# A change to a kernel

A Trainium2 kernel in raw Bass. Each change is traced through the code before it is run; then its result is given, and at the end why.

## The inputs

From the reference program:

~~~python
D_MODEL = 1024
BATCH = 1
SEQ = 256
DEPTH = 2
HEAD_DIM = 64
A_HEADS = 4
IDX_HEADS = 8
IDX_DIM = 64
DSA_TOPK_MAX = 256
DSA_IDX_SCALE = (IDX_HEADS ** -0.5) * (IDX_DIM ** -0.5)
B_HEADS = 4
MOBA_BLOCK = 256
MOBA_TOPK = 3
MOBA_Q_CHUNK = 64
C_HEADS = 8
Q_BLOCK = 128
D_FF = 2816
ROPE_THETA = 10000.0
RMS_EPS = 1e-6
A_WIDTH = A_HEADS * HEAD_DIM
B_WIDTH = B_HEADS * HEAD_DIM
C_WIDTH = C_HEADS * HEAD_DIM
MIX_WIDTH = A_WIDTH + B_WIDTH + C_WIDTH
IN_SIZES = (A_WIDTH, HEAD_DIM, HEAD_DIM, IDX_HEADS * IDX_DIM, IDX_DIM, IDX_HEADS,
            B_WIDTH, B_WIDTH, B_WIDTH,
            C_WIDTH, C_WIDTH, C_WIDTH, C_HEADS, C_WIDTH)
IN_WIDTH = sum(IN_SIZES)
CTX_LEN = 256
GRID_W = 64
N_EVEN = (DEPTH + 1) // 2
N_ODD = DEPTH // 2
EPS = 1e-6
ML_HEADS = 4
ML_DQK = 128
ML_DV = 128
ML_CHUNK = 64
ML_QK_W = ML_HEADS * ML_DQK
ML_W = ML_HEADS * ML_DV
ML_GATES = 4 * ML_HEADS
GLA_HEADS = 4
GLA_DK = 64
GLA_DV = 128
GLA_LR = 16
GLA_TAU = 16.0
GLA_CHUNK = 32
RW_HEAD = 64
def setup_inputs(seed=0):
    out = dict(first_inputs(seed))
    for name, value in second_inputs(seed + 1).items():
        if name != "x":
            out[name + "_2"] = value
    return out
def setup_inputs(seed=0):
    import zlib
    import numpy as np
    out = dict(_drawn_inputs(seed))
    spreads = {}
    factors = {'a_q_norm': 5.354,
     'a_k_norm': 4.771,
     'b_q_norm': 5.813,
     'b_k_norm': 6.247,
     'c_q_norm': 5.351,
     'c_k_norm': 4.983,
     'norm_g_2': 3.111,
     'ffn_conv_b_2': 8.0,
     'ev_conv_b_2': 200.0,
     'ev_gla_b_2': 5.902,
     'ev_head_g_2': 113.06,
     'rw_w1_2': 176.774,
     'rw_w2_2': 172.854,
     'rw_a0_2': 5.859,
     'rw_a1_2': 5.848,
     'rw_a2_2': 5.867,
     'rw_w0_2': 3.816}
    for name, (base, spread) in spreads.items():
        noise = np.random.default_rng([zlib.crc32(name.encode()), seed]).standard_normal(out[name].shape)
        drawn = base * np.exp(spread * noise) if base else spread * noise
        out[name] = jnp.asarray(drawn.astype(out[name].dtype))
    for name, factor in factors.items():
        out[name] = (out[name] * factor).astype(out[name].dtype)
    return out
~~~

## The kernel

This version passes the check below. Parts that the changes do not touch are left out, as marked.

~~~python
from contextlib import ExitStack
from collections import namedtuple
import numpy as np
import concourse.bass as bass
from concourse import mybir
F32 = mybir.dt.float32
F32R = mybir.dt.float32r
ALU = mybir.AluOpType
ACT = mybir.ActivationFunctionType
AX = mybir.AxisListType
E05 = float(np.exp(np.float64(-0.5)))
WS = 2048
# ... lines 13 to 15 left out
WHIGH = RING + NSLOT * WS
# ... lines 17 to 42 left out
        self.eng, self.step, self.steps, self.before = eng, step, 0, None
# ... lines 44 to 54 left out
class Vector(Line):
    def tt(self, o, a, b, op, then=None):
        self.turn()
        self.done(self.eng.tensor_tensor(o, a, b, op), then)
    def tsc(self, o, a, s1, s2, op0, op1, then=None):
        self.turn()
        if op1 is None:
            self.done(self.eng.tensor_scalar(o, a, s1, None, op0), then)
        else:
            self.done(self.eng.tensor_scalar(o, a, s1, s2, op0, op1), then)
    def stt(self, o, a, s, b, op0, op1, then=None):
        self.turn()
        self.done(self.eng.scalar_tensor_tensor(out=o, in0=a, scalar=s, in1=b, op0=op0, op1=op1), then)
    def copy(self, o, i, then=None):
        self.turn()
        self.done(self.eng.tensor_copy(o, i), then)
    def red(self, o, i, op, then=None):
        self.turn()
        self.done(self.eng.tensor_reduce(o, i, AX.X, op), then)
    def peak(self, o, i, then=None):
        self.turn()
        self.done(self.eng.tensor_reduce(o, i, AX.X, ALU.max, negate=True), then)
    def recip(self, o, i, then=None):
        self.turn()
        self.done(self.eng.reciprocal(o, i), then)
# ... lines 80 to 92 left out
    def act(self, o, i, f, then=None, bias=0.0, scale=1.0, total=None):
        self.turn()
        if total is None:
            self.done(self.eng.activation(o, i, f, bias=bias, scale=scale), then)
        else:
            self.done(self.eng.activation(o, i, f, bias=bias, scale=scale, accum_out=total), then)
    def copy(self, o, i, then=None, scale=1.0):
        self.turn()
        self.done(self.eng.activation(o, i, ACT.Copy, scale=scale), then)
class Pool(Line):
    def tt(self, o, a, b, op, then=None):
        self.turn()
        self.done(self.eng.tensor_tensor(o, a, b, op), then)
class Tensor:
    def __init__(self, eng):
        self.eng, self.taken = eng, [()] * 8
    def bank(self, b, *taken_by):
        for tick in self.taken[b]:
            self.eng.wait_ge(*tick)
        self.taken[b] = taken_by
    def mm(self, o, l, r, a, z, then=None):
        ins = self.eng.matmul(o, l, r, start=a, stop=z)
        if then is not None:
            ins.then_inc(*then.of.next(then.key))
    def tr(self, o, i, ident, then=None):
# ... lines 118 to 120 left out
def bc(ap, n):
    return ap.unsqueeze(2).to_broadcast([ap.shape[0], ap.shape[1], n])
# ... lines 123 to 198 left out
def program(nc, dr, out):
    ctx = ExitStack()
    with ctx:
# ... lines 202 to 205 left out
        def signal(name, keys):
            return Signal(sem(name), keys)
# ... lines 208 to 211 left out
        def bank(i):
            return psum[:, i, :]
# ... lines 214 to 218 left out
        small = sb("small", [128, 256])
# ... lines 220 to 222 left out
        SLAB = 43264
# ... lines 224 to 235 left out
        wide = at("wide", [128, SLAB - WHIGH], WHIGH)
# ... lines 237 to 244 left out
        ident = C("ident")
# ... lines 246 to 261 left out
        w_free = signal("w_free", [key for key, _, _ in plan])
# ... lines 263 to 265 left out
        for key, _, _ in plan:
# ... lines 267 to 274 left out
        def landed(key):
            return slot_in[slot_of[key]], slot_load[key]
        def raw(key):
            return ring[:, slot_of[key], 0:width[key]]
# ... lines 279 to 288 left out
        def split_act(A, key):
# ... lines 290 to 292 left out
            se.wait_ge(*landed(key))
# ... lines 294 to 306 left out
        def mms(T, specs, then=None):
            for n, (o, l, r, a, z) in enumerate(specs):
                T.mm(o, l, r, a, z, then if n == len(specs) - 1 else None)
        def trs(T, specs, then=None):
            for n, (o, i) in enumerate(specs):
                T.tr(o, i, ident, then if n == len(specs) - 1 else None)
# ... lines 313 to 346 left out
        XMAT = [wide[:, 4096 * (1 + i):4096 * (2 + i)] for i in range(2)]
        XT = wide[:, 25856:29952].rearrange("p (k t) -> p k t", k=8)
        x_whole = wide[:, 8192:10240].rearrange("p (k t) -> p k t", k=8)
        ntmp = sb("ntmp", [128, 256])
# ... lines 351 to 473 left out
        def ffn_pe(T, i):
# ... lines 475 to 480 left out
            for f in range(22):
                key = ("gu", i, f)
                te.wait_ge(*(w_lo[key] if is_split(key) else landed(key)))
# ... lines 484 to 717 left out
        TWO = range(2)
# ... lines 719 to 741 left out
        HEADS = ([("a", i, 4 + i // 2, i % 2, 19, V0) for i in range(4)]
# ... lines 743 to 782 left out
        def mod_pe(T, l, n, g):
            place, spad, _ = spare_of(l, n)
# ... lines 785 to 789 left out
            T.eng.wait_ge(*landed(key))
# ... lines 791 to 794 left out
        def mod_turn_pe(T, l, n):
            _, _, mrow = spare_of(l, n)
# ... lines 797 to 812 left out
        def mod_vectors(D, l, n):
            place, spad, _ = spare_of(l, n)
# ... lines 815 to 930 left out
        def scores_pe(T, l, it):
# ... lines 932 to 940 left out
            for a, hd in enumerate(heads):
                _, _, qi, half, ki, _ = HEADS[hd]
# ... lines 943 to 1246 left out
        def gate_of(q):
# ... lines 1248 to 1252 left out
            elif q[0] == "e":
                y, scr = YO[:, 0:2] if q[-1] else YO[:, 2:4], arena[:, 10256:10768]
            else:
                y, scr = RYO, wide[:, 20480:20992]
# ... lines 1257 to 1263 left out
        def gate_squares(A, q, n):
            dst, y, col, w, scr, sm, b = gate_of(q)
            if n:
                A.act(small[:, 216:217], ident[:, 0:1], ACT.Sqrt)
# ... lines 1268 to 1271 left out
        def gate_root(A, q):
            sm = gate_of(q)[5]
            A.eng.wait_ge(*gm_ok[q])
            A.act(sm[:, 8:10], sm[:, 8:10], ACT.Sqrt, gr_ok(q))
        def gate_pe(T, q):
            dst, y, col, w, scr, sm, b = gate_of(q)
            T.eng.wait_ge(*md_ok[1 if q[0] == "r" or q[1] == 5 else 0, 1 if q[0] == "c" else 0])
            for n in TWO:
                T.bank(b + n, gd_ok[q, n])
                for k in range(4):
                    T.mm(bank(b + n)[:, 128 * k:128 * k + 128], mD[:, col, 4 * n + k, w:w + 1].to_broadcast([128, 128]),
                         ident, True, True, gb_mm((q, n)) if k == 3 else None)
# ... lines 1284 to 1290 left out
        def gates_dve(D, qs):
            for q in qs:
                sm = gate_of(q)[5]
                D.eng.wait_ge(*gs_ok[q, 1])
                D.stt(sm[:, 4:6], sm[:, 0:2], 1e-6, sm[:, 2:4], ALU.add, ALU.add)
                D.recip(sm[:, 8:10], sm[:, 4:6], gm_ok(q))
                gate_mult(D, q, 1)
            for q in qs:
                dst, y, col, w, scr, sm, b = gate_of(q)
                D.eng.wait_ge(*gr_ok[q])
                for n in TWO:
                    for j in TWO:
                        d = dst[:, j, 512 * n:512 * n + 512]
                        D.stt(d, y[:, j, 512 * n:512 * n + 512], sm[:, 8 + j:9 + j], d, ALU.mult, ALU.add,
                              ga_ok((q, n)) if j else None)
        FOUR = range(4)
# ... lines 1307 to 1315 left out
        LA = wide[:, 2048 * SLOTS[0]:2048 * SLOTS[0] + 2048].rearrange("p (b n) -> p b n", b=4)
        MPF = [wide[:, 2048 * i:2048 * i + 2048] for i in SLOTS[1:]]
        LS1, LS2 = [x.rearrange("p (b n) -> p b n", b=4) for x in MPF]
        MPT = [x.rearrange("p (k t) -> p k t", k=4) for x in MPF]
        RM = [wide[:, 6144 + 512 * i:6656 + 512 * i] for i in TWO]
        GEXA, GEXB, GDX, GQTA, GQTB, GKTA, GKTB, GKZ, GATA, GATB, GQB, GKBT, CMT = [
            wide[:, 7168 + 512 * i:7680 + 512 * i] for i in range(13)]
        GEX, GQT, GKT, GAT = (GEXA, GEXB), (GQTA, GQTB), (GKTA, GKTB), (GATA, GATB)
        GSS = wide[:, 13824:14208]
# ... lines 1325 to 1334 left out
        SUMS = small[:, 0:32].rearrange("p (b h) -> p b h", h=8)
        ORD = ({0: 0, 1: 1, 2: 2, 3: 3}, {1: 0, 0: 1, 3: 2, 2: 3})
        DIAG = (C("U"), C("L"))
        bl = small[:, 64:68]
# ... lines 1339 to 1345 left out
        et_a = signal("et_a", [(n, tb) for n in FOUR for tb in FOUR])
        et_d = signal("et_d", FOUR)
        la_mm, la_ok = [signal(n, FOUR) for n in ("la_mm", "la_ok")]
# ... lines 1349 to 1392 left out
        def before_of(z, tb):
            return [kb for kb in FOUR if ORD[z][kb] <= ORD[z][tb]]
# ... lines 1395 to 1406 left out
        def ev_pe(T):
# ... lines 1408 to 1428 left out
            for n in range(5):
                w = 512 if n < 4 else 16
                for g in TWO:
# ... lines 1432 to 1434 left out
                    for tb in FOUR:
# ... lines 1436 to 1438 left out
                        c = slice(128 * tb, 128 * tb + 128)
                        for k in FOUR:
# ... lines 1441 to 1451 left out
            for tb in FOUR:
# ... lines 1453 to 1458 left out
            for k in range(8):
                T.bank(k, yl_ok[k])
                te.wait_ge(*yn_ok[k])
                trs(T, [(bank(k)[:, 128 * tb:128 * tb + 128], Y8[:, tb, 128 * k:128 * k + 128]) for tb in FOUR], yt_mm(k))
            for k in range(8):
                te.wait_ge(*yl_ok[k])
            for n in TWO:
                for g in TWO:
# ... lines 1467 to 1469 left out
                    for tb in FOUR:
# ... lines 1471 to 1473 left out
                        c = slice(128 * tb, 128 * tb + 128)
                        for k in FOUR:
# ... lines 1476 to 1484 left out
        def mlstm_pe(T):
            te = T.eng
            for t in range(4):
                for z in [x for x in TWO if t == x]:
# ... lines 1489 to 1492 left out
                    for tb in FOUR:
# ... lines 1494 to 1499 left out
                    for tb in FOUR:
                        T.mm(bank(6)[0:4, 128 * tb:128 * tb + 128], MG[:, tb, 8 * z:8 * z + 4], ident, True, True,
# ... lines 1502 to 1511 left out
            for j, ph in STEPS:
                if j < 8 and ph == 0:
                    hd, z, _ = stage_of(j)
# ... lines 1515 to 1517 left out
                    T.mm(bank(5), ident[0:4, hd:hd + 1].to_broadcast([4, 128]), RM[z][0:4, :], True, True, ml_mm(("bm", j)))
# ... lines 1519 to 1527 left out
                if 0 < j < 9 and ph == 3:
                    p = j - 1
                    hd, z, _ = stage_of(p)
# ... lines 1531 to 1541 left out
        def gates_turned(T, z, what):
# ... lines 1543 to 1552 left out
            trs(T, [(bank(b)[:, 4 * tb:4 * tb + 4], src[0:4, 128 * tb:128 * tb + 128]) for tb in FOUR], row_mm((z, what)))
        def mlstm_act(A):
# ... lines 1555 to 1561 left out
            for j, ph in STEPS:
# ... lines 1563 to 1579 left out
                if j % 2 and j < 9 and ph == 3:
                    p = j - 1
                    se.wait_ge(*ml_d["r", p])
                    for tb in FOUR:
# ... lines 1584 to 1596 left out
        def mlstm_dve(D):
            ve = D.eng
            for t in range(4):
                for z in [x for x in TWO if t == x + 1]:
# ... lines 1601 to 1603 left out
                    D.tsc(RM[z][0:4, :], RM[z][0:4, :], -1.0, None, ALU.mult, None, row_d((z, "neg")))
                for z in [x for x in TWO if t == x]:
# ... lines 1606 to 1608 left out
                    D.tt(RG[z][0:4, :], bank(6)[0:4, :], RB[z][0:4, :], ALU.subtract, row_d((z, "g")))
# ... lines 1610 to 1617 left out
            for j, ph in STEPS:
                if j < 8 and ph == 0:
# ... lines 1620 to 1622 left out
                    D.stt(ED.rearrange("p (b t) -> p b t", b=4), bm(STRICT[j % 2], 4), -1e30,
                          bank(5).rearrange("p (b t) -> p b t", b=4), ALU.mult, ALU.add, ml_d(("e", j)))
                if 0 < j < 9 and ph < 3:
# ... lines 1626 to 1628 left out
                    for n in ((0,), (1,), (2, 3))[ph]:
# ... lines 1630 to 1632 left out
                        D.stt(e, bank(6 + n % 2)[:, lo:hi], 128 ** -0.5, e, ALU.mult, ALU.mult, ml_d(("p", p, n)))
                if 0 < j < 9 and ph == 3:
                    p = j - 1
                    hd, z, _ = stage_of(p)
# ... lines 1637 to 1642 left out
                    D.stt(dn[:, 4:8], dn[:, 0:4], -1.0, dn[:, 0:4], ALU.mult, ALU.max)
                    D.tt(dn[:, 4:8], dn[:, 4:8], em[:, 16 * z + hd:16 * z + 16:4], ALU.max)
                    D.recip(dn[:, 8:12], dn[:, 4:8], None if z else ml_d(("r", p)))
                    for tb in FOUR if z else ():
                        y = Y8[:, tb, 128 * hd:128 * hd + 128]
                        D.stt(y, bank(6 + tb // 2)[:, 256 * (tb % 2):256 * (tb % 2) + 128], dn[:, 8 + tb:9 + tb], y,
                              ALU.mult, ALU.add, ml_d(("y", p)) if tb == 3 else None)
                if j > 1 and j % 2 and ph == 1:
                    hd = j // 2 - 1
                    ve.wait_ge(*ml_a["sq", hd])
                    D.red(SUMS[:, :, hd], q8[:, hd, :].rearrange("p (b d) -> p b d", b=4), ALU.add, ml_d(("rd", hd)))
# ... lines 1654 to 1662 left out
        def gla_pe(T):
            te = T.eng
            for t in TICKS:
                if t < 28:
# ... lines 1667 to 1670 left out
                    for c in FOUR:
                        T.mm(bank(0)[:, 128 * c:128 * c + 128], LA[:, c, 256 * z + 128 * hp:256 * z + 128 * hp + 128], w,
                             True, True, gl_mm(("dx", t)) if c == 3 else None)
                for u in unit_at(t, 10):
                    z, v0 = u // 2, 256 * (u % 2)
                    te.wait_ge(*gl_d["st", u])
                    for a in TWO:
                        te.wait_ge(*gl_a["hi", u, a])
                        T.bank(3 + a, gl_d["y", u, a] if z else gl_a["y", u])
                        for n, c in enumerate(chunk_order(z)):
                            s = slice(128 * c, 128 * c + 128)
                            T.mm(bank(3 + a)[:, s], GAT[a][:, s], GV[:, c, v0 + 128 * a:v0 + 128 * a + 128], n == 0, False)
                    for n, c in list(enumerate(chunk_order(z)))[1:]:
                        s = slice(128 * c, 128 * c + 128)
                        for a in TWO:
                            r = slice(64 * a, 64 * a + 64)
                            T.mm(bank(3 + a)[:, s], GQB[r, s], GSS[r, 128 * n - 128:128 * n], False, False,
                                 gl_mm(("os", u)) if n == 3 and a else None)
                for u in unit_at(t, 11):
                    v0 = 256 * (u % 2)
                    te.wait_ge(*gl_d["cm", u])
                    for a in TWO:
                        for c in FOUR:
                            for g in FOUR:
                                r = slice(32 * g, 32 * g + 32)
# ... lines 1696 to 1711 left out
        def scores(T, i):
# ... lines 1713 to 1716 left out
            rows = [slice(64 * a, 64 * a + 64) for a in TWO]
            if kind == "ek":
                te.wait_ge(*gl_d["kt", i])
                T.bank(2, gl_a["kbt", u])
                trs(T, [(bank(2)[:, 128 * c:128 * c + 128], k[:, 128 * c:128 * c + 128]) for c in FOUR], gl_mm(("kbt", u)))
            elif kind == 4:
                for a in TWO:
                    T.bank(3 + a, gl_a["hi", u, a])
                    T.mm(bank(3 + a), ident[0:4, 8:9].to_broadcast([4, 128]), cst[0:4, 0:512], True, False)
# ... lines 1726 to 1728 left out
            if kind > 2:
                m = 16 << (kind - 2)
                for c in FOUR:
# ... lines 1732 to 1736 left out
            elif kind == 2:
                for c in FOUR:
                    for g in FOUR:
# ... lines 1740 to 1744 left out
            else:
# ... lines 1746 to 1748 left out
                for c in FOUR:
                    for g in FOUR:
# ... lines 1751 to 1800 left out
        def decayed(D, i):
# ... lines 1802 to 1813 left out
            elif kind == "eb":
# ... lines 1815 to 1818 left out
            elif kind == 0:
# ... lines 1820 to 1822 left out
            elif kind == 1:
# ... lines 1824 to 1833 left out
        def gla_dve(D):
            ve = D.eng
            D.fill(GKZ, 0.0)
            for t in TICKS:
                for u in unit_at(t, 5):
                    ve.wait_ge(*gl_mm["dx", t])
                    D.tsc(GDX, bank(0), 1360.0, -1360.0, ALU.min, ALU.max, gl_d(("cl", t)))
# ... lines 1841 to 1847 left out
                for u in unit_at(t, 6):
# ... lines 1849 to 1852 left out
                    for n in (1, 2):
                        c = chunk_order(u // 2)[n]
                        D.stt(GSS[:, 128 * n:128 * n + 128], GSS[:, 128 * n - 128:128 * n], bl[:, c:c + 1],
# ... lines 1856 to 1874 left out
                for u in unit_at(t, 13):
                    if u > 1:
                        ve.wait_ge(*gl_a["sq", u])
                        D.red(SUMS[:, :, 2 * u:2 * u + 2], squares_of(u), ALU.add, gl_d(("rd", u)))
# ... lines 1879 to 1883 left out
        def log_parts(i):
# ... lines 1885 to 1887 left out
            return (MG[:, :, 8 * z + 4:8 * z + 8],
                    small[:, 128 + 32 * z:144 + 32 * z].rearrange("p (b n) -> p b n", b=4),
                    small[:, 144 + 32 * z:160 + 32 * z].rearrange("p (b n) -> p b n", b=4))
        def ev_act(A):
            se = A.eng
            norm_act(A, ("e", 0))
            for c in range(13):
# ... lines 1895 to 1899 left out
                elif c < 12:
# ... lines 1901 to 1911 left out
            for n in range(5):
                split_on(split_act, A, ("evt", n, 0))
                for tb in FOUR if n < 4 else ():
# ... lines 1915 to 1919 left out
                    elif n == 1:
                        A.act(MOG[:, tb, 0:512], p, ACT.Sigmoid, then)
                    elif n == 2:
# ... lines 1923 to 1934 left out
            A.act(small[:, 216:217], ident[:, 0:1], ACT.Sqrt)
            split_act(A, ("evo", 1, 0))
            se.wait_ge(*ym_ok[0])
            A.act(small[:, 96:128], small[:, 96:128], ACT.Sqrt, yq_ok(0))
# ... lines 1939 to 1955 left out
        def ev_dve(D):
# ... lines 1957 to 1959 left out
            for c in range(13):
                if c < 8:
# ... lines 1962 to 1964 left out
                    D.stt(y[:, :, 1:256], x[:, :, 0:255], cw[:, 0, c:c + 1], y[:, :, 1:256], ALU.mult, ALU.add)
                    D.stt(y[:, :, 0:255], x[:, :, 1:256], cw[:, 2, c:c + 1], y[:, :, 0:255], ALU.mult, ALU.add, ef_d(c))
# ... lines 1967 to 1978 left out
            for tb in FOUR:
# ... lines 1980 to 1982 left out
            for tb in FOUR:
# ... lines 1984 to 1987 left out
            for i in range(3):
                x, a, b = log_parts(i)
                D.stt(a, x, -1.0, x, ALU.mult, ALU.min, lsn_d(i))
            for i in range(3):
                x, a, b = log_parts(i)
                ve.wait_ge(*lsn_a[i])
                D.stt(x, x, 0.0, a, ALU.min, ALU.subtract, lsn_ok(i))
            both(gla_dve(D), mlstm_dve(D))
            D.tsc(small[:, 32:64], small[:, 0:32], 1.0 / 128, 1e-6, ALU.mult, ALU.add)
            D.recip(small[:, 96:128], small[:, 32:64], ym_ok(0))
            root = small[:, 96:128].rearrange("p (b h) -> p b h", h=8)
            ve.wait_ge(*yq_ok[0])
            for k in range(10):
                if k < 8:
                    y = Y8[:, :, 128 * k:128 * k + 128]
                    D.tt(y, y, bc(root[:, :, k], 128), ALU.mult, yn_ok(k))
                if k > 1:
                    ve.wait_ge(*yh_ok[k - 2])
                    D.stt(xl(512)[:, k - 2, :], bank(k - 2), P("hg2")[:, k - 2:k - 1], xh(512)[:, k - 2, :].bitcast(F32),
                          ALU.mult, ALU.subtract, yl_ok(k - 2))
# ... lines 2008 to 2019 left out
        XX = wide[:, 0:4096].rearrange("p (k t) -> p k t", k=8)
        XM = [x.rearrange("p (k t) -> p k t", k=8) for x in XMAT]
        XMH = [XMAT[0][:, 2048 * i:2048 * i + 2048].rearrange("p (k t) -> p k t", k=8) for i in range(2)]
        K, KK, AK = [wide[:, 12288 + 4096 * i:16384 + 4096 * i].rearrange("p (k t) -> p k t", k=8) for i in range(3)]
        TH, GS, TA = wide[:, 24576:25088], wide[:, 25088:25344], wide[:, 25344:25856]
        R = hc[:, :, :].rearrange("p b (k t) -> p (b k) t", t=256)
        BV = XMAT[0][:, 0:2048].rearrange("p (k t) -> p k t", k=8)
        YZ = XMAT[0][:, 2048:4096].rearrange("p (c k v) -> p c k v", c=4, k=8)
        VZ = XMAT[1].rearrange("p (c k v) -> p c k v", c=8, k=8)
        VT = wide[:, 25856:29952].rearrange("p (k t) -> p k t", k=8)
        SQUARES = [wide[:, 29952 + 512 * i:30464 + 512 * i] for i in range(6)]
        ROOTS = wide[0:16, 25344:25856]
        LW = wide[:, 0:4096].rearrange("p (b n) -> p b n", b=4)
        RYO = wide[:, 12288:14336].rearrange("p (b n) -> p b n", b=2)
        mu = P("mu").rearrange("p (i k) -> p i k", i=6)
        kv = P("kv").rearrange("p (i k) -> p i k", i=3)
        okv = small[:, 64:72]
        PC = small[:, 96:112]
# ... lines 2038 to 2042 left out
        eye = C("eye")
        hs = C("hs")
        PAIR = eye.unsqueeze(1).unsqueeze(1).to_broadcast([128, 2, 4, 64])
        lx = P("lnx").rearrange("p (i k) -> p i k", i=2)
        LEAD = 6
        spare = [[x, 0] for x in [wide[:, 25344:33024]] + [ring[:, i, :] for i in range(3)]]
# ... lines 2049 to 2058 left out
        STFT, SIT, SUT, SATB, SRAB, SKA, SRH = [[blocks(2) for _ in TWO] for _ in range(7)]
        SE13 = [unit(2).rearrange("p (k t) -> p k t", k=4) for _ in TWO]
        SAL, SBE, SE2, SLT, SMJ, STD, SMT, SWW, SUS = [[blocks() for _ in TWO] for _ in range(9)]
# ... lines 2062 to 2065 left out
        ITEMS = [(tb, g) for tb in FOUR for g in TWO]
# ... lines 2067 to 2080 left out
        LWS = [(z, tb, n) for z in TWO for tb in FOUR for n in TWO]
        lw_mm = signal("lw_mm", [x for x in LWS if x[1:] != (3, 1)])
        lw_ok = signal("lw_ok", LWS)
        def chunk(n):
            return n if n < 8 else (3, 2, 1, 0, 7, 6, 5, 4)[n - 8]
        def late(n):
            return chunk(n) >= 4
# ... lines 2088 to 2105 left out
                    + [(n, "rab")] * (new and late(n)) + [(n, "q4")] * new)
        ROUNDS = range(17)
        def scan_keys(names):
            return [key for n in ROUNDS for key in names(n)]
        sc_mm = [signal(f"sc_mm{g}", scan_keys(mm_names)) for g in TWO]
# ... lines 2111 to 2119 stand in the diff
                  "fab": "fab", "m4": "m4"}
        order_of = scan_keys(mm_names)
        bank_no = [{key: 4 * g + n % 4 for n, key in enumerate(order_of)} for g in TWO]
        def scan_bank(g, key):
            return bank(bank_no[g][key])
# ... lines 2125 to 2128 left out
        def decay_item_pe(T, z, tb, n, b):
            te = T.eng
            key = ("rw2", z)
            te.wait_ge(*landed(key))
            w = raw(key)
            s = slice(64 * z, 64 * z + 64)
# ... lines 2135 to 2147 left out
        def scan_pe(T, g):
# ... lines 2149 to 2153 left out
            mm, a_, d_, p_ = sc_mm[g], sc_a[g], sc_d[g], sc_p[g]
            def take(key):
                T.bank(bank_no[g][key], a_[key[0], BY_ACT[key[1]]] if key[1] in BY_ACT else d_[key])
            def quarters(o, terms, then=None):
                for a in FOUR:
                    for k, (l, r) in enumerate(terms):
                        for i in TWO:
                            p = slice(64 * i, 64 * i + 64)
# ... lines 2162 to 2170 left out
            for n in ROUNDS:
                new, old, m = n < 16, n > 0, n - 1
                ka, rh = SKA[g][:, n % 2], SRH[g][:, n % 2]
                values = VZ[:, chunk(m), 4 * g:4 * g + 4, :] if old else None
# ... lines 2175 to 2177 left out
                if new:
                    z, c = n // 8, chunk(n)
                    te.wait_ge(*lw_ok[z, 3, 1])
                    take((n, "cum"))
                    r = slice(64 * (c % 2), 64 * (c % 2) + 64)
                    o = scan_bank(g, (n, "cum")).rearrange("p (k t) -> p k t", k=4)
                    for a in FOUR:
# ... lines 2185 to 2188 left out
                if old:
# ... lines 2190 to 2196 left out
                if old:
                    te.wait_ge(*a_[m, "w"])
# ... lines 2199 to 2204 left out
                if old:
                    te.wait_ge(*a_[m, "us"])
                    if late(m):
                        te.wait_ge(*d_[m, "rab"])
                        one((m, "y"), (SRAB[g][:, 1], values), (SRH[g][:, m % 2], state), (SRAB[g][:, 0], us))
                    if feeds(m):
# ... lines 2211 to 2216 stand in the diff
                yield
                if new:
                    te.wait_ge(*d_[n, "it"])
                    te.wait_ge(*a_[n, "n2"])
# ... lines 2221 to 2223 left out
                if new:
                    te.wait_ge(*a_[n, "n4"])
# ... lines 2226 to 2228 left out
                if new:
                    te.wait_ge(*d_[n, "p"])
                    one((n, "f0"), (tf, eye))
# ... lines 2232 to 2234 left out
                for lev in (2, 3):
                    if new:
                        te.wait_ge(*a_[n, f"m{lev}"])
# ... lines 2238 to 2241 left out
                        elif late(n):
                            pair((n, "rab"), (al, rh), (be, rh))
                    yield
                    if new:
                        te.wait_ge(*d_[n, f"q{lev}"])
                        te.wait_ge(*p_[n, f"mj{lev}"])
                        one((n, f"m{lev + 1}"), (mj, tf))
                        if lev == 2 and feeds(n):
                            pair((n, "fab"), (al, eye), (be, eye))
                    yield
# ... lines 2252 to 2257 stand in the diff
            e13, e2, lt, ww, us = [x[g] for x in (SE13, SE2, SLT, SWW, SUS)]
            uu, tq = SUT[g][:, 0], SUT[g][:, 1]
            mm, a_, d_, p_ = sc_mm[g], sc_a[g], sc_d[g], sc_p[g]
            def take(o, key, scale=1.0):
                se.wait_ge(*mm[key])
                A.copy(o, single(g, key), a_(key), scale=scale)
            def take_both(o, key):
                se.wait_ge(*mm[key])
                A.copy(o, double(g, key), a_(key))
            for n in ROUNDS:
                new, old, m = n < 16, n > 0, n - 1
                if n == 8 and g == 0:
                    decay_act(A, 1)
                if new:
                    se.wait_ge(*mm[n, "cum"])
                    if old:
# ... lines 2274 to 2276 left out
                    A.act(e13, b3, ACT.Exp, a_((n, "e13")))
                    A.act(e2, b3[:, :, 0:64], ACT.Exp, a_((n, "e2")), scale=-1.0)
                if old:
                    take(ww, (m, "w"))
                yield
                if old:
                    take(us, (m, "us"), -1.0)
                yield
                if new:
                    se.wait_ge(*d_[n, "tft"])
# ... lines 2287 to 2293 stand in the diff
                if new:
                    take(tq, (n, "n4"))
                yield
                yield
# ... lines 2298 to 2312 left out
        def scan_pool(G, g):
            ge = G.eng
            hs = slice(4 * g, 4 * g + 4)
            mm, a_, d_, p_ = sc_mm[g], sc_a[g], sc_d[g], sc_p[g]
            for n in ROUNDS:
                new = n < 16
                yield
                if new:
                    z, c = n // 8, chunk(n)
                    ge.wait_ge(*a_[n, "e2"])
                    if n:
                        ge.wait_ge(*mm[n - 1, "q4"])
                    G.tt(SBE[g], K[:, hs, 64 * c:64 * c + 64], SE2[g], ALU.mult, None if late(n) else p_((n, "br")))
                    if late(n):
                        G.tt(SRH[g][:, n % 2], R[:, hs, 64 * c - 256:64 * c - 192], SE13[g][:, :, 0:64], ALU.mult,
# ... lines 2328 to 2330 left out
                if new:
                    ge.wait_ge(*a_[n, "lta"])
# ... lines 2333 to 2350 left out
        def scan_dve(D, g):
# ... lines 2352 to 2354 left out
            hs = slice(4 * g, 4 * g + 4)
            s4 = ST[:, hs, :]
            mm, a_, d_, p_ = sc_mm[g], sc_a[g], sc_d[g], sc_p[g]
            for n in ROUNDS:
                new, old, m = n < 16, n > 0, n - 1
                if new:
                    z, c = n // 8, chunk(n)
                    tok = slice(64 * c, 64 * c + 64)
                    pc = PC[:, 8 * (n % 2) + 4 * g:8 * (n % 2) + 4 * g + 4]
                yield
                if new:
                    ve.wait_ge(*a_[n, "e2"])
                    D.tt(SAL[g], AK[:, hs, tok], e2, ALU.mult)
                    D.tt(SKA[g][:, n % 2], KK[:, hs, tok], e13[:, :, 64:128], ALU.mult, d_((n, "ak")))
                    D.copy(pc, e13[:, :, 0 if z else 63], d_((n, "pc")))
                yield
                if new:
                    ve.wait_ge(*mm[n, "lta"])
                    D.tt(tft, double(g, (n, "lta")), over(near[:, z:z + 2, :]), ALU.mult, d_((n, "tft")))
                    D.tt(it, PAIR, tft, ALU.subtract, d_((n, "it")))
                if old and late(m):
                    ve.wait_ge(*mm[m, "y"])
                    y = YZ[:, chunk(m) - 4, hs, :]
# ... lines 2378 to 2381 left out
                if old and feeds(m):
                    ve.wait_ge(*mm[m, "s"])
                    po = bc(PC[:, 8 * (m % 2) + 4 * g:8 * (m % 2) + 4 * g + 4], 64)
                    if m % 8 == 0:
                        D.tt(s4, single(g, (m, "s")), po, ALU.mult, d_((m, "s")))
                    else:
# ... lines 2388 to 2393 stand in the diff
                    D.tt(it[:, 1], it[:, 1], single(g, (n, "n3")), ALU.add, d_((n, "n3")))
                yield
                if new:
                    ve.wait_ge(*mm[n, "p"])
                    D.tt(tft[:, 1], it[:, 1], single(g, (n, "p")), ALU.add, d_((n, "p")))
                yield
                yield
                for lev in (2, 3):
                    if new:
# ... lines 2403 to 2407 left out
                        elif late(n):
# ... lines 2409 to 2417 left out
        def lead(one, other):
            for _ in range(LEAD):
                next(one)
            both(one, other)
        def tile_done(i, k):
            return w_free["rkv", i, k // 2] if k % 2 else rw_mm["rkv"[i], k]
        def low_rank(T, i):
            name, rows, b = LOW[i]
            te = T.eng
            te.wait_ge(*landed((name,)))
            te.wait_ge(*mix_ok[i])
            w = raw((name,))
# ... lines 2430 to 2434 left out
        def feature(T, i, k, x, cols, taken):
            key = ("rkv", i, k // 2)
            T.eng.wait_ge(*landed(key))
            w = raw(key)
# ... lines 2439 to 2443 left out
        def head_sums(T, k):
# ... lines 2445 to 2448 left out
            T.mm(bank(6)[0:16, :], hs[:, 14 - 2 * k:30 - 2 * k], SQUARES[k % 6], k == 0, k == 7, rw_mm(("kk", k)))
        def rwkv_pe(T):
# ... lines 2451 to 2455 left out
            te.wait_ge(*landed(key))
            te.wait_ge(*rw_act["low", 4])
            w = raw(key)
# ... lines 2459 to 2473 left out
            for k in range(8):
# ... lines 2475 to 2477 left out
                for j in (2 * k - 8, 2 * k - 7) if k > 3 else ():
                    T.bank(4 + j % 4, n4_ok[j])
                    for a in TWO:
                        T.mm(bank(4 + j % 4)[64 * a:64 * a + 64, :], ident[0:16, 2 * j + a:2 * j + a + 1].to_broadcast([16, 64]),
# ... lines 2482 to 2487 left out
            for i, (tb, g) in enumerate(ITEMS):
                decay_item_pe(T, 0, tb, g, 4 + i % 4)
                T.bank(i % 2, rw_dve["vz", i], vz_a[i])
                trs(T, [(bank(i % 2)[:, 128 * a:128 * a + 128], VT[:, 4 * g + a, 128 * tb:128 * tb + 128]) for a in FOUR],
                    rw_mm(("vz", i)))
                T.bank(2 + i % 2, rw_dve["bv", i])
                te.wait_ge(*rw_dve["rk", i])
# ... lines 2495 to 2512 stand in the diff
                    te.wait_ge(*landed(key))
                    w = raw(key)
                    for tb in TWO:
                        b = 2 * n + tb
# ... lines 2517 to 2522 stand in the diff
                            T.mm(bank(b), XT[:, 4 * g + k, 128 * tb:128 * tb + 128], w[:, 512 * k:512 * k + 512],
                                 g == 0 and k == 0, g == 1 and k == 3, then)
        def features(T, i, x, lo, done, taken_d, taken_a):
            for k in range(8):
                key = ("rkv", i, k // 2)
                if k % 2 == 0:
                    T.eng.wait_ge(*landed(key))
                w = raw(key)
# ... lines 2531 to 2535 left out
        def rwkv_act(A):
# ... lines 2537 to 2543 left out
            for k in range(8):
                se.wait_ge(*tile_done(1, k))
                A.act(KK[:, k, :], bank(k % 4), ACT.Identity, scale=kv[:, 0, k:k + 1])
# ... lines 2547 to 2551 left out
            A.act(small[:, 216:217], ident[:, 0:1], ACT.Sqrt)
            se.wait_ge(*rw_mm["kk", 7])
            A.act(ROOTS, bank(6)[0:16, :], ACT.Sqrt, rw_act(("root", 0)))
# ... lines 2555 to 2557 left out
            for k in (0, 2, 4, 6):
                se.wait_ge(*tile_done(2, k))
                A.copy(VT[:, k, :], bank(k % 4), rw_act(("v", k)))
            A.act(small[:, 216:217], ident[:, 0:1], ACT.Sigmoid)
            for i, (tb, g) in enumerate(ITEMS):
# ... lines 2563 to 2571 stand in the diff
                se.wait_ge(*wo_mm[n])
                A.copy(RYO[:, 0, 512 * n:512 * n + 512], bank(2 * n), wo_a(n))
                gate_squares(A, ("r", 0), n)
            gate_root(A, ("r", 0))
        def low_act(A, i):
# ... lines 2577 to 2580 left out
            elif i == 5:
                A.act(GS, bank(b)[:, 0:256], ACT.Sigmoid, rw_act(("low", i)))
            else:
                A.copy(TA[0:64, :], bank(b)[0:64, :], rw_act(("low", i)))
        def value_rows(line, i, cc, then):
            tb, g = ITEMS[i]
            p4 = bank(i % 2).rearrange("p (k d) -> p k d", k=4)
            for a in TWO:
                line.copy(VZ[64 * a:64 * a + 64, 2 * tb + cc, 4 * g:4 * g + 4, :], p4[64 * cc:64 * cc + 64, :, 64 * a:64 * a + 64],
                          then if a else None)
        def mix(D, i, to, lo=0):
            for k in range(8):
                D.stt(to[:, k, :], XX[:, k, lo:512], mu[:, i, k:k + 1], XT[:, k, lo:512], ALU.mult, ALU.add,
# ... lines 2594 to 2597 left out
        def unit_keys(D, j):
            D.eng.wait_ge(*rw_mm["kb", j])
            D.tt(KK[:, j, :], KK[:, j, :], bank(4 + j % 4), ALU.mult)
            D.tt(AK[:, j, :], AK[:, j, :], KK[:, j, :], ALU.mult, n4_ok(j))
        def rwkv_dve(D):
# ... lines 2603 to 2608 left out
            D.tsc(XX, XT, -1.0, None, ALU.mult, None)
            for q, n in enumerate((1, -1, 1, -1)):
                a, b = max(n, 0), 256 + min(n, 0)
                d = XX[:, 2 * q:2 * q + 2, a:b]
                D.tt(d, d, XT[:, 2 * q:2 * q + 2, a - n:b - n], ALU.add)
            for q, n in ((2, 64), (3, -64)):
                a, b = 256 + max(n, 0), 512 + min(n, 0)
                d = XX[:, 2 * q:2 * q + 2, a:b]
                D.tt(d, d, XT[:, 2 * q:2 * q + 2, a - n:b - n], ALU.add)
            for c in FOUR:
                d, s = [x[:, c, 256:512].rearrange("p (r c) -> p r c", r=4) for x in (XX, XT)]
# ... lines 2620 to 2623 left out
            D.tsc(okv, kv[:, 1, :], -1.0, 1.0, ALU.mult, ALU.add)
# ... lines 2625 to 2628 left out
            for k in range(8):
                ve.wait_ge(*rw_act["kk", k])
                D.tsc(K[:, k, :], AK[:, k, :], kv[:, 1, k:k + 1], okv[:, k:k + 1], ALU.mult, ALU.add)
# ... lines 2632 to 2638 left out
            D.tsc(ROOTS, ROOTS, 1e-12, None, ALU.max, None)
            D.recip(ROOTS, ROOTS, rq_ok(0))
# ... lines 2641 to 2654 left out
            for k in range(8):
                D.stt(BV[:, k, :], R[:, k, :], kv[:, 2, k:k + 1], K[:, k, 256:512], ALU.mult, ALU.mult, rw_dve(("rk", k)))
# ... lines 2657 to 2659 left out
            for i in range(8):
                ve.wait_ge(*rw_mm["vz", i])
                value_rows(D, i, 1, rw_dve(("vz", i)))
                if i == 0:
# ... lines 2664 to 2693 stand in the diff
                D.copy(RYO[:, 1, 512 * n:512 * n + 512], bank(2 * n + 1), wo_d(n))
                if n == 0:
                    gate_mult(D, ("r", 0), 0)
            gates_dve(D, GATES[4:5])
        block = ctx.enter_context(nc.Block())
        @block.tensor
        def _(eng):
# ... lines 2701 to 2715 left out
        def _(eng):
# ... lines 2717 to 2732 left out
        def _(eng):
# ... lines 2734 to 2737 left out
            D.tt(pick, ident[:, 0:2], ident[:, 32:34], ALU.add)
            for i in (64, 96):
                D.tt(pick, pick, ident[:, i:i + 2], ALU.add)
# ... lines 2741 to 2752 left out
        def _(eng):
# ... lines 2754 to 2764 left out
            lead(scan_pool(G, 0), scan_pool(G, 1))
        @block.sync
        def _(eng):
            eng.dma_start(cst[:, :], dr["cst"]).then_inc(ld_cst, 16)
            eng.dma_start(prm[:, :], dr["prm"]).then_inc(ld_prm, 16)
            eng.dma_start(cx[:, 0:CXA], dr["cxa"]).then_inc(ld_cx, 16)
            eng.dma_start(h[:, :, :], dr["x"]).then_inc(ld_x, 16)
            eng.dma_start(hc[:, :, :], dr["ctx"]).then_inc(ld_ctx, 16)
            for key, src, w in plan:
# ... lines 2774 to 2780 stand in the diff
            eng.wait_ge(stored, 16)
def constants():
    i = np.arange(128)[:, None]
    j = np.arange(128)[None, :]
    out = {}
    out["ident"] = (i == j)
# ... lines 2787 to 2811 left out
def tile_nk(w, widths, order=None):
    K, N = w.shape
# ... lines 2814 to 2824 left out
def tile_col(w, cb=128):
    K, N = w.shape
# ... lines 2827 to 2855 left out
def kernel(**inputs):
    import concourse.bacc as _bacc
    from concourse.bass_utils import run_bass_kernel_spmd as _run
# ... lines 2859 to 2887 left out
def more_constants(out):
# ... lines 2889 to 2898 left out
    for name, parts in (("near", [near, near.T, near]), ("ms", [p < q, p > q]), ("mi", [p <= q, p >= q]),
                        ("joins", joins + [x.T for x in joins]), ("eye", [p == q])):
        out[name] = np.tile(np.concatenate(parts, 1), (2, 1))
    s = np.arange(32)[None, :]
    out["hs"] = (s == 14 + i // 64)
# ... lines 2904 to 2921 left out
def more_layout(a, x):
# ... lines 2923 to 2934 left out
    a["rg2"] = x["rw_g2_2"][0]
# ... lines 2936 to 2962 left out
CB = {k: CONST.pop(k) for k in ("tri2", "near", "ms", "mi", "bones", "joins", "eye", "hs")}
# ... lines 2964 to 2969 left out
~~~

## The check

Each version is built for the chip and then run in the instruction-level simulator with its race detector on. The run must end, and the outputs must be finite and agree with the reference within bounds. A version can fail by a data race, a semaphore race, a deadlock, NaN or inf, wrong values, a read of memory that it has not written, or a refusal by the build. The simulator fills memory that was never written with NaN and refuses most reads of bytes that still belong to an earlier tile.

## Change 1, to the kernel above

~~~diff
--- before.py
+++ after.py
@@ -2111,9 +2111,10 @@
         sc_a = [signal(f"sc_a{g}", scan_keys(act_names)) for g in TWO]
         sc_d = [signal(f"sc_d{g}", scan_keys(dve_names)) for g in TWO]
         sc_p = [signal(f"sc_p{g}", [(n, x) for n in range(16) for x in ("br", "mj1", "mj2", "mj3")]) for g in TWO]
-        on_ok, onr_ok, onn_ok = [signal(n, [0]) for n in ("on_ok", "onr_ok", "onn_ok")]
+        on_ok, onr_ok, onn_ok = [signal(n, TWO) for n in ("on_ok", "onr_ok", "onn_ok")]
         yt2_mm, rg_mm, yg_ok = [signal(n, range(8)) for n in ("yt2_mm", "rg_mm", "yg_ok")]
         yc_ok = signal("yc_ok", range(8))
+        NM, NV, NR = [x.rearrange("p (c k) -> p c k", c=4) for x in (small[:, 0:32], small[:, 32:64], small[:, 112:144])]
         wo_mm = signal("wo_mm", TWO)
         wo_a, wo_d = [signal(n, TWO) for n in ("wo_a", "wo_d")]
         BY_ACT = {"cum": "e2", "w": "w", "us": "us", "lta": "lta", "n2": "n2", "n4": "n4", "f0": "f0", "m2": "m2", "m3": "m3",
@@ -2211,6 +2212,10 @@
                         te.wait_ge(*a_[m, "fab"])
                         one((m, "s"), (SATB[g][:, 1], values), (SATB[g][:, 0], us))
                 yield
+                if n == 16:
+                    yield
+                    yield
+                    return
                 if new:
                     te.wait_ge(*d_[n, "tft"])
                     pair((n, "n2"), (tt_, tf), (tf, tt_))
@@ -2252,6 +2257,39 @@
                 if new:
                     te.wait_ge(*a_[n, "m4"])
                     one((n, "q4"), (uu, tt_))
+                yield
+        def turned_pe(T, k):
+            g = k // 4
+            w = raw(("rg2",))
+            b = 4 * g + k % 2
+            T.bank(b, yc_ok[k])
+            T.eng.wait_ge(*onn_ok[g])
+            for c in FOUR:
+                for i in TWO:
+                    p = slice(64 * i, 64 * i + 64)
+                    T.mm(bank(b)[p, 64 * c:64 * c + 64], YZ[p, c, k, :], eye[p, :], True, True,
+                         yt2_mm(k) if c == 3 and i else None)
+            T.eng.wait_ge(*landed(("rg2",)))
+            T.bank(b + 2, yg_ok[k])
+            T.mm(bank(b + 2)[:, 0:256], w[:, 128 * k:128 * k + 128], GS, True, True,
+                 w_free(("rg2",)) if k == 7 else rg_mm(k))
+        def outputs_pe(T, g):
+            yield from scan_pe(T, g)
+            for k in range(4 * g, 4 * g + 4):
+                turned_pe(T, k)
+                yield
+        def outputs_act(A, g):
+            yield from scan_act(A, g)
+            for _ in FOUR:
+                yield
+        def outputs_dve(D, g):
+            yield from scan_dve(D, g)
+            for k in range(4 * g, 4 * g + 4):
+                y = XT[:, k, 0:256]
+                D.eng.wait_ge(*yt2_mm[k])
+                D.stt(y, bank(4 * g + k % 2)[:, 0:256], lx[:, 0, k:k + 1], BV[:, k, :], ALU.mult, ALU.add, yc_ok(k))
+                D.eng.wait_ge(*(w_free[("rg2",)] if k == 7 else rg_mm[k]))
+                D.tt(y, y, bank(4 * g + 2 + k % 2)[:, 0:256], ALU.mult, yg_ok(k))
                 yield
         def scan_act(A, g):
             se = A.eng
@@ -2287,7 +2325,15 @@
                     if old:
                         se.wait_ge(*p_[m, "mj3"])
                     A.copy(lt, double(g, (n, "lta"))[:, 0], a_((n, "lta")))
-                yield
+                if n == 16 and g == 0:
+                    A.act(small[:, 216:217], ident[:, 0:1], ACT.Sqrt)
+                yield
+                if n == 16:
+                    yield
+                    se.wait_ge(*on_ok[g])
+                    A.act(NR[:, :, 4 * g:4 * g + 4], NR[:, :, 4 * g:4 * g + 4], ACT.Sqrt, onr_ok(g))
+                    yield
+                    return
                 if new:
                     take_both(SUT[g], (n, "n2"))
                 yield
@@ -2388,6 +2434,25 @@
                         D.tt(s4, s4, single(g, (m, "s")), ALU.add)
                         D.tt(s4, s4, po, ALU.mult, d_((m, "s")))
                 yield
+                if m >= 12:
+                    c = chunk(m) - 4
+                    y, s, a = YZ[:, c, hs, :], ntmp[:, :].rearrange("p (k v) -> p k v", k=4), NM[:, c, hs]
+                    D.red(a, y, ALU.add)
+                    D.stt(y, bc(a, 64), -1.0 / 64, y, ALU.mult, ALU.add)
+                    D.tt(s, y, y, ALU.mult)
+                    D.red(NV[:, c, hs], s, ALU.add)
+                elif old and m < 8 and g == 0:
+                    D.tsc(BV[:, m, :], BV[:, m, :], lx[:, 1, m:m + 1], None, ALU.add, None)
+                if n == 16:
+                    D.tsc(NV[:, :, hs], NV[:, :, hs], 1.0 / 64, 64e-5, ALU.mult, ALU.add)
+                    D.recip(NR[:, :, hs], NV[:, :, hs], on_ok(g))
+                    yield
+                    ve.wait_ge(*onr_ok[g])
+                    for c in FOUR:
+                        y = YZ[:, c, hs, :]
+                        D.tt(y, y, bc(NR[:, c, hs], 64), ALU.mult, onn_ok(g) if c == 3 else None)
+                    yield
+                    return
                 yield
                 if new:
                     ve.wait_ge(*mm[n, "n3"])
@@ -2495,18 +2560,8 @@
                 T.mm(bank(2 + i % 2)[:, 0:256], bones, BV[:, i, :], True, True, rw_mm(("bv", i)))
             te.wait_ge(*rw_dve["bv", 7])
             te.wait_ge(*vz_a[7])
-            lead(scan_pe(T, 0), scan_pe(T, 1))
-            te.wait_ge(*onn_ok[0])
-            te.wait_ge(*landed(("rg2",)))
-            w = raw(("rg2",))
-            for k in range(8):
-                T.bank(k % 4, yc_ok[k])
-                trs(T, [(bank(k % 4)[0:64, 128 * c:128 * c + 128], YZ[:, c, k, :]) for c in FOUR], yt2_mm(k))
-                T.bank(4 + k % 4, yg_ok[k])
-                T.mm(bank(4 + k % 4)[:, 0:256], w[:, 128 * k:128 * k + 128], GS, True, True,
-                     w_free(("rg2",)) if k == 7 else rg_mm(k))
+            lead(outputs_pe(T, 0), outputs_pe(T, 1))
             gate_pe(T, ("r", 0))
-            te.wait_ge(*yg_ok[7])
             for n in TWO:
                 for g in TWO:
                     key = ("rwo", n, g)
@@ -2517,6 +2572,8 @@
                         if g == 0:
                             T.bank(b, wo_d[n] if tb else wo_a[n])
                         for k in FOUR:
+                            if n == 0 and tb == 0:
+                                te.wait_ge(*yg_ok[4 * g + k])
                             then = None
                             if k == 3:
                                 then = w_free(key) if tb else wo_mm(n) if g else None
@@ -2563,9 +2620,7 @@
                 decay_item_act(A, 0, tb, g, 4 + i % 4)
                 se.wait_ge(*rw_mm["vz", i])
                 value_rows(A, i, 0, vz_a(i))
-            lead(scan_act(A, 0), scan_act(A, 1))
-            se.wait_ge(*on_ok[0])
-            A.act(small[:, 112:144], small[:, 112:144], ACT.Sqrt, onr_ok(0))
+            lead(outputs_act(A, 0), outputs_act(A, 1))
             se.wait_ge(*yg_ok[7])
             split_three(split_act, A, 4)
             for n in TWO:
@@ -2664,30 +2719,7 @@
                     ve.wait_ge(*rw_act["v", 6])
                 ve.wait_ge(*rw_mm["bv", i])
                 D.tt(BV[:, i, :], bank(2 + i % 2)[:, 0:256], VT[:, i, 256:512], ALU.mult, rw_dve(("bv", i)))
-            lead(scan_dve(D, 0), scan_dve(D, 1))
-            Y3 = YZ.rearrange("p c k v -> p (c k) v")
-            S3 = wide[:, 0:2048].rearrange("p (n v) -> p n v", v=64)
-            a_, b_, c_ = small[:, 0:32], small[:, 32:64], small[:, 112:144]
-            D.red(a_, Y3, ALU.add)
-            D.tsc(a_, a_, 1.0 / 64, None, ALU.mult, None)
-            D.tt(Y3, Y3, bc(a_, 64), ALU.subtract)
-            D.tt(S3, Y3, Y3, ALU.mult)
-            D.red(a_, S3, ALU.add)
-            D.tsc(b_, a_, 1.0 / 64, 64e-5, ALU.mult, ALU.add)
-            D.recip(c_, b_, on_ok(0))
-            ve.wait_ge(*onr_ok[0])
-            D.tt(Y3, Y3, bc(c_, 64), ALU.mult, onn_ok(0))
-            for k in range(8):
-                ve.wait_ge(*yt2_mm[k])
-                p4 = bank(k % 4)[0:64, :].rearrange("p (c h t) -> p c h t", c=4, h=2)
-                y = XT[:, k, 0:256]
-                for a in TWO:
-                    D.copy(y[64 * a:64 * a + 64, :].rearrange("p (c t) -> p c t", c=4), p4[:, :, a, :],
-                           yc_ok(k) if a else None)
-                D.tsc(y, y, lx[:, 0, k:k + 1], lx[:, 1, k:k + 1], ALU.mult, ALU.add)
-                D.tt(y, y, BV[:, k, :], ALU.add)
-                ve.wait_ge(*(w_free[("rg2",)] if k == 7 else rg_mm[k]))
-                D.tt(y, y, bank(4 + k % 4)[:, 0:256], ALU.mult, yg_ok(k))
+            lead(outputs_dve(D, 0), outputs_dve(D, 1))
             split_three(split_dve, D, 4)
             for n in TWO:
                 ve.wait_ge(*w_free["rwo", n, 1])
@@ -2774,7 +2806,8 @@
                 if key in slot_before:
                     eng.wait_ge(*w_free[slot_before[key]])
                 if key in AFTER_SCAN:
-                    eng.wait_ge(*on_ok[0])
+                    for g in TWO:
+                        eng.wait_ge(*sc_mm[g][15, "y"])
                 eng.dma_start(raw(key), src).then_inc(slot_in[slot_of[key]], 16)
             eng.wait_ge(*ga_ok[("c", 5, 0), 1])
             eng.dma_start(out, h[:, :, :]).then_inc(stored, 16)
~~~

### Trace

1. The diff, hunk by hunk.
 - Signals `on_ok`, `onr_ok`, `onn_ok` get keys `TWO`; `NM`, `NV`, `NR` view `small` 0:32, 32:64, 112:144.
 - `scan_pe` at n == 16: two extra yields, then return.
 - New `turned_pe`, `outputs_pe/act/dve`: banks 4g+k%2 and 4g+2+k%2, `XT[:, k, 0:256]`, `BV`, `GS`, `rg2`.
 - `scan_act`: dummy Sqrt on `small[:, 216:217]`, then Sqrt on `NR`.
 - `scan_dve`: per-chunk statistics through `ntmp`, `lx` bias folded into `BV`, normalisation of `YZ`.
 - The PE, ACT and DVE tails after the scans are removed; the `yg_ok` waits move into the `rwo` loop.
 - `AFTER_SCAN` loads wait on `sc_mm[g][15, "y"]` instead of `on_ok[0]`.

2. Statistics. `m >= 12` gives n = 13..16, with chunk(12..15) = 7, 6, 5, 4, so c = 3, 2, 1, 0. The backward contribution to `YZ[:, c, hs, :]` is added in the segment before, on the same engine. `D.red(a, y)` sums 64 values into [128,4]; `D.stt(y, bc(a, 64), -1/64, y, mult, add)` subtracts the mean; the square goes to `ntmp`, 4×64 = 256 columns. Variance·1/64 + 64e-5, reciprocal, Sqrt: the same formula as before. `NM` and `NV` columns for the two groups are disjoint. `PC` is 96:112 and `NR` starts at 112. Closed.

3. Bias. `elif old and m < 8 and g == 0` runs for m = 0..7, once per k. `BV` was finished on the DVE before the scan. The later `stt` gives yT·lx0 + (BV + lx1), which equals the old result apart from rounding. Closed.

4. Turning. Is `T.mm(bank(b)[p, 64c:64c+64], YZ[p, c, k, :], eye[p, :])` the old transpose? `eye` is tiled twice over the partitions, so each half holds a 64×64 identity. The output at partition 64i+v, column 64c+t is head half i, value v, token t. The old code placed `p4[:, :, a, :]` at `y[64a:64a+64]` in (c t) order, which is the same. The two halves write different quadrants; the Trainium skill's PSUM page ties the measured collision to one bank × quadrant. Closed.

5. Segments. A round has 12 segments: cum, us, y/s, n2, n3, p, f0, four for `lev`, and q4. In round 16 the DVE does statistics in segment 4 and normalisation in 5; ACT does Sqrt in 5; PE does k = 4g from segment 6; the DVE does the same from segment 6. DVE 5 waits on ACT 5, which waits on DVE 4; PE 6 waits on DVE 5. No cycle there. Group 0 reaches k = 3 at segment 9, and group 1 reaches k = 4 six segments after group 0 reached k = 0, so the signals are raised in key order 0..7.

6. Banks. `T.bank(b, yc_ok[k])` waits on the scan's last reader of the bank, and group g keeps to banks 4g..4g+3. k = 2 reuses bank 4g after `yc_ok` of k-2. For k = 7 the `rg_mm` signal is replaced by `w_free`, and the DVE waits accordingly. Closed.

7. Destination. `XT[:, k, 0:256]` is `wide[25856+512k : 26112+512k]`. Formerly it was written after both scans. Now `outputs_dve(D, 0)` writes k = 0..3 while group 1 is still scanning. Who else owns those bytes? `spare = [[x, 0] for x in [wide[:, 25344:33024]] + ...]` feeds the scan buffers. `[[blocks(2) for _ in TWO] for _ in range(7)]` takes 14 blocks of 2·4·64 = 512 columns, 7168 of the 7680 there. The allocator's body is left out; the pair `[x, 0]` reads as a region with an offset starting at zero. Filled in order:
 - STFT group 0: 25344:25856; STFT group 1: 25856:26368
 - SIT group 0: 26368:26880; SIT group 1: 26880:27392
 - SUT group 0: 27392:27904; SUT group 1: 27904:28416.
 So k = 0 writes 25856:26112, the first half of group 1's STFT. k = 1 and k = 3 fall on group 0's finished buffers; k = 2 falls on group 1's SIT.

8. Is that half still live? `lead` advances group 0 by six segments. Group 0's round 16 segment 6 is segment 16·12+6 = 198, paired with group 1's segment 192, round 15 segment 12. There the PE issues `one((n, "q4"), (uu, tt_))`. `tft[:, 1]` is what the DVE finishes before `one((n, "f0"), (tf, eye))`, so `tf` is half 1 and `tt_` is half 0, though the unpacking line is left out. `tt_` of group 1 is thus wide 25856:26112, exactly the k = 0 destination.

9. What orders the two? The DVE writes after `D.eng.wait_ge(*yt2_mm[k])` with k = 0 and the `stt`'s turn. The PE raises `yt2_mm(0)` in group 0's segment 6. If `both` steps its first argument first, that lies before group 1's q4 in the PE stream, so `yt2_mm[0]` says nothing about q4's read. q4 itself waits for `a_[n, "m4"]`, an ACT signal that does not hold back this DVE write. The body of `both` is left out; if it steps the second argument first, q4 precedes `yt2_mm(0)` in the PE's in-order stream and this write is ordered.

10. k = 2 on group 1's SIT: by then group 1 is in round 16, with no `new` work, and `it` was last needed by p in round 15. Closed. k = 4..7 are written after group 1's scan, with group 0 finished. Closed.

11. Ring loads. `sc_mm[g][15, "y"]` for both groups comes after the chain through `us`, `ww`, and q4, so scan buffers in the ring have been consumed. Would `rg2` itself be in `AFTER_SCAN`? Then group 0's `landed(("rg2",))` on PE would precede group 1's (15, "y") on the same queue, a deadlock. The list is left out, so this stays undecided.

12. Tail. PE waits on `yg_ok[4g+k]` in the n == 0, tb == 0 trips before each `XT` read; later trips follow in order. ACT keeps `se.wait_ge(*yg_ok[7])`. Closed.

13. Weighing. The riskiest new access is the early DVE write of `XT[:, 0, 0:256]` over group 1's live `tt_`; no printed wait protects it against the q4 read under first-argument-first stepping. It rests on three omitted details that the names make likely. The `AFTER_SCAN` question ranks below it. The forecast is a data race.

Verdict before the run: it fails with a data race (chance of passing: 40 in 100).

### Result

The version failed with a data race.

~~~text
RaceCondition: Single-core race (core 0)
WRITE(wide_57) without proper synchronization with prior op READ(wide_57) which is PE instruction #18002, but this WRITE is only synchronized with PE instructions through #18000.
Prior Instruction I-21025 :  PE Matmult wait:S[sc_a1]>=187 out=[dt.float32@psum_set+2048:[[4096, 64], [1, 64]]] in=[dt.float32@wide_57_set+25856:[[33024, 64], [1, 64]], dt.float32@wide_57_set+27904:[[33024, 64], [1, 64]]] start_tensor_calc=True stop_tensor_calc=True tile_size=(64, 64) tile_position=(0, 0) 
Current Instruction I-33457 : DVE TensorScalarPtr wait:S[onn_ok]>=1 out=[dt.float32@wide_57_set+25856:[[33024, 128], [1, 256]]] in=[dt.float32@psum_set:[[4096, 128], [1, 256]], dt.float32@prm_set+372:[[836, 128], [1, 1]], dt.float32@wide_57_set+4096:[[33024, 128], [1, 256]]] op0=AluOpType.mult reverse0=False op1=AluOpType.add reverse1=False apply_transpose=False is_tensor_scalar_addr=False is_scalar_tensor_tensor=True is_tensor_tensor_scan=False negate_second_output=False  update:S[yc_ok]++1
~~~

## Trying a fix

Steps 7 to 9 already found it: PE #18002 is group 1's round 15 `q4` read of `tt_` at wide 25856, with `uu` at 27904. The DVE `stt` for `k = 0` writes 25856 onward, and `yt2_mm[0]` covers PE only through #18000. This write must wait for `sc_mm[1][15, "q4"]`.

~~~diff
--- before.py
+++ after.py
@@ -2288,4 +2288,6 @@
                 y = XT[:, k, 0:256]
                 D.eng.wait_ge(*yt2_mm[k])
+                if k == 0:
+                    D.eng.wait_ge(*sc_mm[1][15, "q4"])
                 D.stt(y, bank(4 * g + k % 2)[:, 0:256], lx[:, 0, k:k + 1], BV[:, k, :], ALU.mult, ALU.add, yc_ok(k))
                 D.eng.wait_ge(*(w_free[("rg2",)] if k == 7 else rg_mm[k]))
~~~

The `q4` signal ends the last PE read of `tt_`, so the write then follows it. For `k = 2` the turning matmul already stands behind all of group 1's round 15 in the PE queue. A deadlock is the new risk: `q4` needs `m4`, whose printed DVE input is `q3`, likely issued one segment before this wait; `yc_ok[0]` is only needed afterwards. A left-out user of `small`, or an `AFTER_SCAN` load, may still fail. Chance of passing: 77 in 100.

The patched version gave wrong values.

~~~text
output 0 (1, 256, 1024): relative error 2.633e-02 (under 2e-2 is asked for); farthest at (0, 17, 595): 3.127033233642578 for 4.511528015136719
~~~

### A second try, on top of the first

The first race is gone; the patch fell short, and wrong values now show. `BY_ACT` has no `q4`, so `take` passes `d_[n, "q4"]` to `T.bank` as the bank's reader: the DVE consumes `q4`, likely adding it to `tt_` for the PE's (15, "us") read. The LEAD of six puts group 0's `k = 0` write before group 1's last segment of round 15 in the DVE stream. In this kernel each DVE instruction waits for the one before it (its turn), so this is no race, yet that add meets overwritten bytes at wide 25856, or overwrites `XT[:, 0, 0:256]`. No wait can cure this; with this destination the write has to come later in the stream. `us` stands in segment 1 of group 1's round 16, counted from zero, so to follow it `k = 0` must move from segment 5 to 8. Three yields before the loops in `outputs_pe` and `outputs_dve` supply that, and `yt2_mm[0]` then follows `us`, replacing the `q4` wait.

~~~diff
--- before.py
+++ after.py
@@ -2276,4 +2276,6 @@
         def outputs_pe(T, g):
             yield from scan_pe(T, g)
+            for _ in range(3):
+                yield
             for k in range(4 * g, 4 * g + 4):
                 turned_pe(T, k)
@@ -2285,9 +2287,9 @@
         def outputs_dve(D, g):
             yield from scan_dve(D, g)
+            for _ in range(3):
+                yield
             for k in range(4 * g, 4 * g + 4):
                 y = XT[:, k, 0:256]
                 D.eng.wait_ge(*yt2_mm[k])
-                if k == 0:
-                    D.eng.wait_ge(*sc_mm[1][15, "q4"])
                 D.stt(y, bank(4 * g + k % 2)[:, 0:256], lx[:, 0, k:k + 1], BV[:, k, :], ALU.mult, ALU.add, yc_ok(k))
                 D.eng.wait_ge(*(w_free[("rg2",)] if k == 7 else rg_mm[k]))
~~~

Group 1's last add on the DVE and its `us` read on the PE now precede the write to `XT[:, 0, 0:256]`. Both groups shift equally, so keys stay in order 0 to 7, and the turning at segment 8 needs only `onn_ok[0]`, earlier bank readers and, as before, `landed(("rg2",))`, which makes a deadlock unlikely. The remaining risk is a second source of wrong values, such as a left-out user of the `small` columns, or a later reader of `tt_`. Chance of passing: 80 in 100.

The patched version passed the check.

The pass confirms the later place of `k = 0`; the patched version was not run on a chip. It cures the overlap. Both groups' turning starts three segments later; group 1's three yields are more order than needed, since its `k = 4` came after `k = 3` anyway. "This write must wait for `sc_mm[1][15, "q4"]`" asked too little. The first try's claim that `q4` ends the last PE read of `tt_` is also wrong if `us` reads `tt_`, as the second try takes it to. The DVE's use of `tt_` is guessed from left-out lines, and no run separates it from the `us` read.

## Why change 1 failed

The rule of the race, that a write must be ordered after the earlier read, comes from the message. In the older kernel the DVE waited for `yt2_mm`, which the PE issued after both scans. The Trainium skill's PSUM and TensorE pages say MATMULs complete in program order, which protected the read.

The second fault has another rule: within one engine whose instructions each wait for the one before, the stream order decides which value a buffer holds, so a buffer may be reused only after the last instruction that needs its old value, on any engine. A semaphore wait cannot move a write behind later work of its own stream. Before the change the whole DVE tail stood after `lead(scan_dve(D, 0), scan_dve(D, 1))`, so that stream order was right too.

On a chip the DVE may overwrite `tt_` while q4 still waits, corrupting what q4 reads (timing-dependent, not run); the second fault does not depend on timing.

The trace in hindsight. The forecast was right. Steps 8 and 9 decided it, and what they say of the q4 read and its missing order holds. Steps 7 to 9 inferred the allocator, the unpacking of `tt_` and the body of `both` from left-out lines; the message settles the address and that the q4 read follows the signalled matmul. The trace stopped at q4 and did not ask who needs group 1's block afterwards, which the wrong values of the first try brought out. Steps 6 and 10 also lean on left-out lines (the scan's bank readers, the users of `it`). Step 11's doubt, a deadlock if `rg2` were in `AFTER_SCAN`, is settled by the patched version, which keeps that wait and runs.

To carry over. When a tail is interleaved with a staggered scan, compare the column range of each tail destination with the other group's scratch blocks. Check that the last use of the block on every engine is ordered before the write, and that the writing engine's own stream has no later use of the block's old value.
